# A change to a kernel

A Trainium2 kernel in raw Bass. Each change is traced through the code before it is run; then its result is given, and at the end why.

## The inputs

From the reference program:

~~~python
D_MODEL = 1024
BATCH = 1
SEQ = 512
DEPTH = 2
N_MIXERS = 2
N_A_LAYERS = (DEPTH + 1) // 2
N_B_LAYERS = DEPTH // 2
DA_HEADS = 8
DA_HEAD_DIM = 64
DA_V_DIM = 2 * DA_HEAD_DIM
Q_BLOCK = 128
REL_BUCKETS = 32
REL_MAX_EXACT = REL_BUCKETS // 2
REL_MAX_DIST = 128
SGU_CHUNK = 128
SGU_WIDTH = D_MODEL
SGU_GROUPS = 8
SGU_GROUP_DIM = SGU_WIDTH // SGU_GROUPS
D_FF = 2816
N_MOD = 9
EPS = 1e-6
NEG_INF = -1e30
DEPTH_2 = 1
N_HGRN_LAYERS = (DEPTH_2 + N_MIXERS - 1) // N_MIXERS
N_ATTN_LAYERS = (DEPTH_2 - 1 + N_MIXERS - 1) // N_MIXERS
HGRN_HEAD_DIM = 128
HGRN_HEADS = D_MODEL // HGRN_HEAD_DIM
HGRN_CHUNK = 64
ATTN_HEADS = 16
ATTN_HEAD_DIM = D_MODEL // ATTN_HEADS
DILATED_GROUPS = ((128, 1), (512, 4), (2048, 16))
N_GROUPS = len(DILATED_GROUPS)
ATTN_BLOCK = 128
MLP_HIDDEN = 4 * D_MODEL
NORM_EPS = 1e-6
_drawn_inputs = setup_inputs
def setup_inputs(seed=0):
    out = dict(first_inputs(seed))
    for name, value in second_inputs(seed + 1).items():
        if name != "x":
            out[name + "_2"] = value
    return out
def setup_inputs(seed=0):
    import zlib
    import numpy as np
    out = dict(_drawn_inputs(seed))
    spreads = {}
    factors = {'attn_q_norm': 3.355,
     'attn_k_norm': 4.014,
     'attn_lq2': 7.506,
     'attn_lk2': 5.257,
     'sgu_ln_g': 2.996,
     'sgu_ln_b': 8.0,
     'norm_mix_2': 3.493,
     'norm_mlp_2': 11.484,
     'norm_final_2': 8.091,
     'hgrn_out_norm_2': 14.789}
    for name, (base, spread) in spreads.items():
        noise = np.random.default_rng([zlib.crc32(name.encode()), seed]).standard_normal(out[name].shape)
        drawn = base * np.exp(spread * noise) if base else spread * noise
        out[name] = __import__('jax').numpy.asarray(drawn.astype(out[name].dtype))
    for name, factor in factors.items():
        out[name] = (out[name] * factor).astype(out[name].dtype)
    return out
~~~

## The kernel

This version passes the check below. Parts that the changes do not touch are left out, as marked.

~~~python
import math
from contextlib import ExitStack
import numpy as np
import concourse.bass as bass
from concourse import mybir
F32 = mybir.dt.float32
F32R = mybir.dt.float32r
I32 = mybir.dt.int32
ACT = mybir.ActivationFunctionType
ALU = mybir.AluOpType
P = 128
D = 1024
S = 512
DB = D // P
# ... lines 15 to 19 left out
TW = 256
KB = 8
# ... lines 22 to 24 left out
STRIP = S + P
NEG = -1e30
HS = S // 2
# ... lines 28 to 32 left out
V_LN = 256
# ... lines 34 to 39 left out
def shape_constants():
# ... lines 41 to 58 left out
    bucket = np.where(rel < exact, rel, np.minimum(large, BUCKETS - 1))
    bucket = np.where(rel < 0, BUCKETS, bucket)
# ... lines 61 to 73 stand in the diff
    pairs = op.nb // 2
# ... lines 75 to 85 stand in the diff
            k0 += nb * P
    def norm(layer, i):
        ops.append(Op("norm", gain=("gain", layer, i), shift=(layer, i),
                      pre=V_LN + 48 if layer == 1 and i == 0 else None))
    for layer in range(2):
# ... lines 91 to 93 left out
        if layer == 0:
            ops.append(Op("attn"))
            ops.append(Op("down", w="attn_w_o", layer=0, row=0, kb=8, gate=(layer, 1), last=True, early=7))
        else:
# ... lines 98 to 110 stand in the diff
    x, c, fin = 8, 0, 1
    down, ups = None, []
    for op, then in zip(ops, ops[1:]):
        op.then = then.kind
    for op in ops:
        op.t0, op.x0, op.n0, op.h0, op.v0, op.a0, op.c0 = t, x, n, h, v, a, c
# ... lines 117 to 138 left out
        elif op.kind in ("norm", "final"):
# ... lines 140 to 229 left out
HG_RESTS = 16
# ... lines 231 to 246 left out
        kind, j = HG_TILES[u // 2]
# ... lines 248 to 303 left out
def build_program(nc, ins, out):
    ops, T = make_plan()
    with ExitStack() as ctx:
        def sb(name, shape, dt=F32):
            return ctx.enter_context(nc.sbuf_tensor(name, shape, dt))
        def sem(name):
            return ctx.enter_context(nc.semaphore(name))
        x = sb("x", [P, DB * S])
        h_hi = sb("h_hi", [P, DB * S], F32R)
        h_lo = sb("h_lo", [P, DB * S], F32R)
        a_hi_t = sb("act_hi", [P, DB * S], F32R)
        a_lo_t = sb("act_lo", [P, DB * S], F32R)
# ... lines 316 to 322 stand in the diff
        rstd = sb("rstd", [P, S])
        ident = sb("ident", [P, P])
# ... lines 325 to 328 left out
        gain = sb("gain", [P, 2, 3, DB])
        half_gate = sb("half", [P, 2, 2, DB])
# ... lines 331 to 345 left out
        ps = [ctx.enter_context(nc.psum_tensor(f"bank{i}", [P, S], F32)) for i in range(8)]
        bias_rows = nc.dram_tensor("bias_rows", (HEADS, STRIP), F32).ap()
        bias_rep = nc.dram_tensor("bias_rep", (HEADS, P, STRIP), F32).ap()
# ... lines 349 to 392 left out
        hg_g = scr[:, 1024:2048].rearrange("p (h t) -> p h t", h=2)
        hg_f = scr[:, 2048:4096].rearrange("p (b t) -> p b t", b=2)
        hg_k = scr[:, 4096:6144].rearrange("p (b t) -> p b t", b=2)
# ... lines 396 to 401 stand in the diff
        w_hi = sem("w_hi")
        w_lo = sem("w_lo")
        w_rest = sem("w_rest")
        blk_mm = sem("blk_mm")
# ... lines 406 to 426 left out
        x_upd = sem("x_upd")
# ... lines 428 to 441 left out
        h_lo_s = sem("h_lo_s")
        act1 = sem("act1")
        v_done = sem("v_done")
        a_hi_s = sem("a_hi_s")
        a_lo_s = sem("a_lo_s")
        chain = sem("chain")
# ... lines 448 to 483 left out
        hg_far = sem("hg_far")
# ... lines 485 to 490 stand in the diff
        def shift_col(op, kb):
            layer, i = op.shift
# ... lines 493 to 500 left out
        def blk(t, n):
            return t[:, bass.ds(n * S, S)] if not isinstance(n, int) else t[:, n * S:(n + 1) * S]
        def bcast(ap, dims):
            return bass.AP(tensor=ap.tensor, offset=ap.offset, ap=[list(ap.ap[0])] + dims)
# ... lines 505 to 524 left out
        n_tiles = T
        tile_kb = [KB] * T
# ... lines 527 to 546 stand in the diff
            def weight(slot, t, src, kb=KB, skip_wait=False):
                if not skip_wait:
# ... lines 549 to 555 stand in the diff
                kb = s % 8
                sp.wait_ge(mod_ok, 1)
                if s >= 4:
                    sp.wait_ge(ada_ch, s - 3)
# ... lines 560 to 606 left out
            for op in ops:
# ... lines 608 to 629 left out
                elif op.kind in ("down", "upsq"):
                    kb = op.kb if op.kind == "down" else KB
                    row = op.row if op.kind == "down" else 0
                    col = op.col if op.kind == "upsq" else 0
                    w = tile_src(op.w, op.layer, row, kb)
                    for i in range(0, 2):
                        for s in range(2):
                            weight(s, op.t0 + 2 * i + s, w[:, :, bass.ds(i * 2 * TW + (col + s * TW), TW)], kb)
                            if op.t0 == mask_t0 and s == 1:
# ... lines 639 to 644 stand in the diff
                            if op.t0 == 8:
                                sp.wait_ge(bias_d, 16)
                                for hd in range(4 * i + 2 * s, 4 * i + 2 * s + 2):
                                    src = bass.AP(tensor=bias_rows.tensor, offset=hd * STRIP, ap=[[0, P], [1, STRIP]])
                                    sp.dma_start(bias_rep[hd], src).then_inc(bias_d, 16)
                elif op.kind == "attn":
                    w = tile_src("attn_w_qkv", 0, 0, KB)
                    for i in range(12):
                        if i == 2:
                            sp.wait_ge(x_upd, op.x0)
                            sp.wait_ge(bias_d, 16 * (1 + HEADS))
                            for hd in range(HEADS):
                                src = bass.AP(tensor=bias_rep.tensor, offset=hd * P * STRIP + P - 1,
# ... lines 658 to 672 left out
                elif op.kind == "final":
                    for tb in range(TB):
                        sp.wait_ge(fin_a, tb + 1)
                        sp.wait_ge(fin_c, tb + 1)
                        sp.dma_start(out[0, tb * P:(tb + 1) * P, :], fin_nat[:, tb, :]).then_inc(out_d, 16)
                    sp.wait_ge(out_d, 16 * TB)
# ... lines 679 to 687 stand in the diff
        def natural_out(act, op, dst, func, conv):
            for t in range(4):
                for tb in range(TB):
                    act.wait_ge(blk_mm, 2 * (op.t0 + t) + tb // 2 + 1)
# ... lines 692 to 694 left out
        def attn_act(act, op, conv, inverse_root):
            def unit_out(u):
                j, k = attn_unit(u)
                act.wait_ge(blk_mm, 2 * op.t0 + u + 1)
                bank = ps[u if u < 4 else u % 2]
# ... lines 700 to 757 left out
        def hgrn_act(act, op, conv, inverse_root):
# ... lines 759 to 783 left out
            for step in hgrn_sequence():
# ... lines 785 to 831 left out
                elif step[0] == "hn":
# ... lines 833 to 836 left out
                    act.copy(blk(a_hi_t, hd)[:, HS:S].rearrange("p (u t) -> p u t", u=2), turned(sq[:, b, HS:S]))\
                       .then_inc(a_hi_s, 1)
# ... lines 839 to 852 stand in the diff
                conv(slot, t0 + step * i)
            def square(n, kb, x_count, pre=None, npre=0):
                act.wait_ge(x_upd, x_count)
# ... lines 856 to 858 left out
                if pre is not None:
                    if kb >= 2:
                        act.wait_ge(pre_ssq_done, 5 * npre + max(1, kb - 2))
# ... lines 862 to 917 left out
            for op in ops:
                nxt = op.t0 + 2
                if op.kind in ("norm", "final"):
# ... lines 921 to 980 left out
                    if op.then != "attn":
# ... lines 982 to 998 stand in the diff
                                act.wait_ge(v_done, 4 * i + (op.v0 + m + 3))
                                act.activation(blk(a_hi_t, 4 * i + m), ps[m][:], ACT.Copy).then_inc(a_hi_s, 1)
# ... lines 1001 to 1088 left out
        def hgrn_dve(dve, op, link):
# ... lines 1090 to 1120 left out
            def keep(j, s):
# ... lines 1122 to 1128 left out
                else:
# ... lines 1130 to 1133 left out
                    src = bcast(ps[2 + s % 2][:], dims)
                    dve.copy_predicated(dst, mask.bitcast(I32), src).then_inc(hg_pc, 1)
                dve.wait_ge(hg_pc, 9 * j + 2 + s)
            for step in hgrn_sequence():
# ... lines 1138 to 1144 stand in the diff
                elif step[0] == "prep":
                    _, j, b = step
# ... lines 1147 to 1176 left out
        def _(dve):
            links = [0]
            def link(ins_):
                links[0] += 1
                ins_.then_inc(chain, 1)
                dve.wait_ge(chain, links[0])
# ... lines 1183 to 1352 left out
            link(dve.tensor_scalar(neg_lam, neg_lam, -LAMBDA_INIT, None, ALU.add))
            def scale_x(op, kbs):
# ... lines 1355 to 1362 stand in the diff
                        continue
                    x_half(late, 6, 1)
# ... lines 1365 to 1395 left out
                elif op.kind == "up":
                    for i in range(0, op.nb // 2):
                        if op.t0 == 0 and i == 1:
                            dve.wait_ge(bias_sb, 1)
# ... lines 1400 to 1421 stand in the diff
                                   .then_inc(v_done, 1)
                                dve.wait_ge(a_hi_s, 4 * i + (op.a0 + m + 1))
# ... lines 1424 to 1429 stand in the diff
                        xb = blk(x, nb)
                        acc = ps[nb if op.early and nb < 4 else 4 + nb % 2]
                        if op.gate:
                            ins_ = dve.scalar_tensor_tensor(xb, acc[:], gate_col(op, nb), xb, ALU.mult, ALU.add)
# ... lines 1434 to 1439 stand in the diff
                        ssq_add(op.n0, 5, op.pre, pres)
# ... lines 1441 to 1476 left out
                    def low(g):
                        dve.wait_ge(a_hi_s, op.a0 + g + 1)
                        dve.tensor_tensor(blk(a_lo_t, g), sq[:, g % 2, :], blk(a_hi_t, g).bitcast(F32),
                                          ALU.subtract).then_inc(a_lo_s, 1)
# ... lines 1481 to 1682 left out
        def _(pe):
            def product(dst, w_h, w_l, m_h, m_l, first, last):
                pe.matmul(dst, w_h, m_h, start=first, stop=False)
                pe.matmul(dst, w_h, m_l, start=False, stop=False)
                return pe.matmul(dst, w_l, m_h, start=False, stop=last)
            def w_half(t, hf):
# ... lines 1689 to 1699 stand in the diff
                for kb in range(kbs):
                    if tile is not None and kb % 4 == 0:
                        w_half(tile, kb // 4)
                    last = pe.matmul(dst, w_at(w_lo_t, t, kb, b * P, (b + 1) * P), blk(m_hi, kb),
                                     start=False, stop=kb == kbs - 1)
                last.then_inc(blk_mm, 1)
                if sums:
# ... lines 1707 to 1713 stand in the diff
                    pe.matmul(dst, w, blk(m_lo, kb), start=False, stop=False)
                if tile is not None:
                    w_half(tile, (k1 + 3) // 4 - 1)
                for kb in range(k0, k1):
# ... lines 1718 to 1723 stand in the diff
                        w_half(tile, 1)
                    tok = slice(kb * S + tb * P, kb * S + (tb + 1) * P)
                    pe.matmul(dst, h_hi[:, tok], w_at(w_hi_t, t, kb), start=kb == 0, stop=False)
                    pe.matmul(dst, h_hi[:, tok], w_at(w_lo_t, t, kb), start=False, stop=False)
                    last = pe.matmul(dst, h_lo[:, tok], w_at(w_hi_t, t, kb), start=False, stop=kb == KB - 1)
# ... lines 1729 to 1863 left out
            for grp, (c0, n) in enumerate(((0, 72), (128, 72), (V_LN, V_COLS - V_LN))):
                mm = pe.transpose(ps[1][:, c0:c0 + n], vrow[0:n, grp, :], ident[0:n, 0:n])
# ... lines 1866 to 1878 stand in the diff
                            pe.matmul(ps[6][0:HEADS, :], b_table, b_onehot[:, 0:S], start=True, stop=True)
                            pe.matmul(ps[5][0:HEADS, 0:P], b_table, b_onehot[:, S:STRIP], start=True, stop=True)\
# ... lines 1881 to 1883 left out
                        for s in range(2):
# ... lines 1885 to 1895 left out
                            for b in range(2):
                                if s == 0:
                                    pe.wait_ge(v_done, 2 * i + (op.v0 + b + 1))
                                elif 2 * i + op.a0 + b > 1:
                                    pe.wait_ge(a_lo_s, 2 * i + (op.a0 + b - 1))
# ... lines 1901 to 1909 stand in the diff
                                first_units(op, norm, npre - 1)
                                continue
                            for b in range(2):
                                pe.wait_ge(a_lo_s, 4 * i + (op.a0 + 2 * s + b - 3))
                                unit(ps[2 * s + b][:], t, b, h_hi, h_lo, tile=None if b else t)
                elif op.kind == "down":
                    a0 = op_operand(op)
                    for i in range(0, 2):
                        for s in range(2):
# ... lines 1919 to 1935 left out
                            if op.early and i == 0:
                                w_half(t, 1)
                                for kb in range(op.early, KB):
                                    pe.wait_ge(a_lo_s, a0 + kb + 1)
                                    for b in range(2):
                                        mm = unit_part(ps[2 * s + b][:], t, b, a_hi_t, a_lo_t, kb, kb + 1, KB)
                                        if kb == KB - 1:
                                            mm.then_inc(blk_mm, 1)
                                continue
# ... lines 1945 to 1950 stand in the diff
                                            pe.wait_ge(a_lo_s, a0 + kb + 1)
# ... lines 1952 to 1955 left out
                                for b in range(2):
                                    pe.wait_ge(a_lo_s, a0 + op.kb)
# ... lines 1958 to 2033 left out
~~~

## The check

Each version is built for the chip and then run in the instruction-level simulator with its race detector on. The run must end, and the outputs must be finite and agree with the reference within bounds. A version can fail by a data race, a semaphore race, a deadlock, NaN or inf, wrong values, a read of memory that it has not written, or a refusal by the build. The simulator fills memory that was never written with NaN and refuses most reads of bytes that still belong to an earlier tile.

## Change 1, to the kernel above

~~~diff
--- before.py
+++ after.py
@@ -61,13 +61,33 @@
     onehot = (np.arange(BUCKETS + 1)[:, None] == bucket[None, :]).astype(np.float32)
     return consts, onehot
 C_CAUSAL, C_FOLD, C_MASK = (2 + LEVELS) * P, (3 + LEVELS) * P, (3 + LEVELS) * P + 32
+PIECES = 7
+SUMS = {3: 1, 4: 3, 6: 5}
+class Tiles:
+    def __init__(self, ops, total):
+        self.seven = set()
+        for op in ops:
+            if op.kind in ("up", "upsq"):
+                self.seven |= set(range(op.t0 + op.std, op.t0 + op.nb))
+        rest0 = next(op.t0 for op in ops if op.kind == "hgrn") + 2
+        self.rest0 = rest0
+        self.pos, self.hi, self.lo, self.dv, self.mm, self.sv = [0], [0], [0], [0], [0], [0]
+        for t in range(total):
+            seven, dve = t in self.seven, rest0 <= t < rest0 + HG_RESTS
+            for table, step in ((self.pos, 7 if seven else 4), (self.hi, 7 if seven else 2),
+                                (self.lo, 5 if seven else 0 if dve else 2), (self.dv, 6 * seven),
+                                (self.mm, 6 * seven), (self.sv, int(seven))):
+                table.append(table[-1] + step)
+    def at(self, place):
+        t = next(t for t in range(len(self.pos) - 1) if self.pos[t + 1] > place)
+        return t, place - self.pos[t]
 class Op:
     def __init__(self, kind, wg=None, wu=None, w=None, layer=0, col=0, row=0, nb=0, kb=KB, ada=0, gate=None,
-                 gain=None, shift=None, last=False, pre=None, early=0):
+                 gain=None, shift=None, last=False, pre=None, early=0, std=None):
         self.kind, self.wg, self.wu, self.w, self.layer = kind, wg, wu, w, layer
         self.col, self.row, self.nb, self.kb, self.ada = col, row, nb, kb, ada
         self.gate, self.gain, self.shift, self.last, self.pre = gate, gain, shift, last, pre
-        self.early, self.then, self.groups = early, None, None
+        self.early, self.then, self.groups, self.std = early, None, None, std
 def ada_block(g):
     return (0, 2 + g) if g < 7 else (1, g - 7)
 def ada_steps(op, i):
@@ -75,11 +95,11 @@
     return range(op.c0 + op.ada * i // pairs, op.c0 + op.ada * (i + 1) // pairs)
 def make_plan():
     ops = []
-    def ffn(layer, which, gate, ada):
+    def ffn(layer, which, gate, ada, std=(8, 8, 6)):
         k0 = 0
         for g, nb in enumerate((8, 8, 6)):
             ops.append(Op("up", wg=f"{which}_wg", wu=f"{which}_wu", layer=layer, col=k0, nb=nb,
-                          ada=ada[g]))
+                          ada=ada[g], std=std[g]))
             if ada[g]:
                 ops.append(Op("adafin"))
             ops.append(Op("down", w=f"{which}_wd", layer=layer, row=k0, kb=nb, gate=(layer, gate), last=g == 2))
@@ -98,13 +118,16 @@
             ops.append(Op("sgu"))
             ops.append(Op("down", w="sgu_w_out", layer=0, row=0, kb=8, gate=(layer, 1), last=True))
         norm(layer, 2)
-        ffn(layer, "ffn2", 2, (8, 8, 8) if layer == 0 else (8, 0, 0))
+        if layer == 0:
+            ffn(layer, "ffn2", 2, (8, 16, 8))
+        else:
+            ffn(layer, "ffn2", 2, (0, 0, 0), (4, 0, 0))
     ops.append(Op("norm", gain=("vec", V_NORM2), shift=None, pre=V_LN + 56))
     ops.append(Op("hgrn"))
     ops.append(Op("down", w="hgrn_w_out_2", layer=0, row=0, kb=8, gate=None, last=True, early=6))
     ops.append(Op("norm", gain=("vec", V_NORM2 + 8), shift=None))
     for g in range(4):
-        ops.append(Op("upsq", w="mlp_w1_2", layer=0, col=g * D))
+        ops.append(Op("upsq", w="mlp_w1_2", layer=0, col=g * D, nb=4, std=4 if g == 0 else 0))
         ops.append(Op("down", w="mlp_w2_2", layer=0, row=g * D, kb=8, gate=None, last=g == 3))
     ops.append(Op("final", gain=("vec", V_NORM2 + 16)))
     t = x = n = h = v = a = c = 0
@@ -316,7 +339,10 @@
         w_raw = sb("w_raw", [P, 2, KB, TW])
         w_hi_t = sb("w_hi_t", [P, 4, 4, TW], F32R)
         w_lo_t = sb("w_lo_t", [P, 4, 4, TW], F32R)
+        scr_at = nc.sbuf_base
         scr = sb("scr", [P, 12288])
+        t_hi_t = nc.alloc_sbuf_tensor_at("t_hi_t", [P, 4, 4, HS], F32R, offset=scr_at)
+        t_lo_t = nc.alloc_sbuf_tensor_at("t_lo_t", [P, 4, 4, HS], F32R, offset=scr_at + 4 * 4096)
         hidden = sb("hidden", [P, 8 * S])
         sq = sb("sq", [P, 2, S])
         ssq = sb("ssq", [P, S])
@@ -396,6 +422,8 @@
         hg_q = scr[:, 6144:8192].rearrange("p (b t) -> p b t", b=2)
         hg_mask = scr[:, 8192:8192 + LEVELS * S].rearrange("p (l a n t) -> p l a n t", l=LEVELS, a=2, n=4)
         hg_both = scr[:, 11776:11776 + S]
+        t_y22, t_y12, t_r1, t_r2 = [scr[:, c:c + 1024].rearrange("p (k t) -> p k t", k=4)
+                                    for c in (8192, 9216, 10240, 11264)]
         hg_near = hidden[:, 0:2 * S]
         hg_far_p = hidden[:, 2 * S:8 * S]
         raw_in = [sem("raw_in0"), sem("raw_in1")]
@@ -485,6 +513,13 @@
         fin_t = sem("fin_t")
         fin_c = sem("fin_c")
         out_d = sem("out_d")
+        st_mm = sem("st_mm")
+        st_dv = sem("st_dv")
+        st_snap = sem("st_snap")
+        st_fin = sem("st_fin")
+        t_raw = sem("t_raw")
+        t_cast = sem("t_cast")
+        t_ok = sem("t_ok")
         def gain_col(op, kb):
             g = op.gain
             return gain[:, g[1], g[2], kb:kb + 1] if g[0] == "gain" else vec[:, g[1] + kb:g[1] + kb + 1]
@@ -527,20 +562,41 @@
         for op in ops:
             if op.kind == "down":
                 tile_kb[op.t0:op.t0 + 4] = [op.kb] * 4
-        rest0 = next(op.t0 for op in ops if op.kind == "hgrn") + 2
+        tiles = Tiles(ops, T)
+        rest0 = tiles.rest0
         def on_dve(t):
             return rest0 <= t < rest0 + HG_RESTS
-        def pool_tiles(t):
-            return t if t < rest0 else max(rest0, t - HG_RESTS)
         mask_t0 = next(op.t0 for op in ops if op.kind == "down" and op.layer == 1 and op.w == "ffn2_wd" and op.row)
         def half_rows(t, hf):
             return slice(4, tile_kb[t]) if hf else slice(0, 4)
         def half_at(t, hf):
-            return (2 * t + hf) % 4
+            return (tiles.pos[t] // 2 + hf) % 4
         def w_at(w, t, kb, c0=0, c1=TW):
             return w[:, half_at(t, kb // 4), kb % 4, c0:c1]
         def w_rows(w, t, k0, k1):
             return w[:, half_at(t, k0 // 4), k0 % 4:(k1 - 1) % 4 + 1]
+        w_hi_q = w_hi_t[:].rearrange("p a k n -> p (a k n)").rearrange("p (q k n) -> p q k n", q=8, k=4)
+        w_lo_q = w_lo_t[:].rearrange("p a k n -> p (a k n)").rearrange("p (q k n) -> p q k n", q=8, k=4)
+        def piece(w, t, j):
+            return w[:, (tiles.pos[t] + j) % 8]
+        def raw_quarter(t, n, k):
+            return w_raw[:, t % 2, 4 * k:4 * k + 4, n * P:(n + 1) * P]
+        def quarter_bank(i):
+            return ps[i][:].rearrange("p (k n) -> p k n", k=4)
+        def freed(eng, place):
+            if place < 0:
+                return
+            t, j = tiles.at(place)
+            if t in tiles.seven and j < 6:
+                eng.wait_ge(st_mm, tiles.mm[t] + j + 1)
+            else:
+                eng.wait_ge(blk_mm, 2 * (t + 1))
+        def seven_banks(s):
+            return (ps[1], ps[2], ps[3]) if s else (ps[0], ps[4], ps[5])
+        def snaps(s):
+            return [hidden[:, 1024 * s + 512 * r:1024 * s + 512 * r + 512] for r in range(2)]
+        def h_quarter(h, k, half):
+            return h[:].rearrange("p (k t) -> p k t", t=S)[:, 4 * k:4 * k + 4, half * HS:half * HS + HS]
         block = ctx.enter_context(nc.Block())
         @block.sync
         def _(sp):
@@ -549,7 +605,9 @@
                     if on_dve(t - 2):
                         sp.wait_ge(w_rest, 4 * (t - 1 - rest0))
                     else:
-                        sp.wait_ge(w_lo, 2 * pool_tiles(t - 1))
+                        sp.wait_ge(w_lo, tiles.lo[t - 1])
+                        if t - 2 in tiles.seven:
+                            sp.wait_ge(st_dv, tiles.dv[t - 1])
                 sp.dma_start(w_raw[:, slot, 0:kb, :], src).then_inc(raw_in[slot], 16)
             def ada_step(s):
                 layer, m = ada_block(s // 8)
@@ -639,6 +697,7 @@
                                 if i == 0:
                                     sp.wait_ge(sg_go, 8)
                                     sp.wait_ge(ada_red, 16)
+                                    sp.wait_ge(t_ok, 4)
                                 c0, c1 = (0, 4 * S) if i == 0 else (4 * S, LEVELS * S)
                                 sp.dma_start(scr[:, 8192 + c0:8192 + c1], ins["consts"][:, C_MASK + c0:C_MASK + c1])\
                                   .then_inc(mix_d, 16)
@@ -679,9 +738,18 @@
         @block.gpsimd
         def _(pool):
             for t in range(n_tiles):
+                if t in tiles.seven:
+                    pool.wait_ge(raw_in[t % 2], 16 * (t // 2 + 1))
+                    nc.gpsimd.tensor_tensor(raw_quarter(t, 1, 0), raw_quarter(t, 1, 0), raw_quarter(t, 1, 1), ALU.add)\
+                      .then_inc(w_lo, 1)
+                    for j, n, k in ((0, 0, 0), (1, 1, 0), (2, 1, 1), (5, 0, 1)):
+                        pool.wait_ge(w_hi, tiles.hi[t] + j + 1)
+                        nc.gpsimd.tensor_tensor(piece(w_lo_q, t, j), raw_quarter(t, n, k),
+                                                piece(w_hi_q, t, j).bitcast(F32), ALU.subtract).then_inc(w_lo, 1)
+                    continue
                 for hf in range(0 if on_dve(t) else 2):
                     k = half_rows(t, hf)
-                    pool.wait_ge(w_hi, 2 * t + hf + 1)
+                    pool.wait_ge(w_hi, tiles.hi[t] + hf + 1)
                     nc.gpsimd.tensor_tensor(w_rows(w_lo_t, t, k.start, k.stop), w_raw[:, t % 2, k],
                                             w_rows(w_hi_t, t, k.start, k.stop).bitcast(F32), ALU.subtract)\
                       .then_inc(w_lo, 1)
@@ -839,14 +907,104 @@
         @block.scalar
         def _(act):
             def conv_half(slot, t, hf):
+                if hf == 0 or t > 2 and tiles.at(tiles.pos[t] - 5)[0] in tiles.seven:
+                    freed(act, tiles.pos[t] + 2 * hf + 1 - 8)
                 if hf == 0:
-                    if t >= 2:
-                        act.wait_ge(blk_mm, 2 * (t - 1))
                     act.wait_ge(raw_in[slot], 16 * (t // 2 + 1))
                 k = half_rows(t, hf)
                 act.copy(w_rows(w_hi_t, t, k.start, k.stop), w_raw[:, slot, k]).then_inc(w_hi, 1)
+            def cast_piece(t, j):
+                freed(act, tiles.pos[t] + j - 8)
+                if j == 0:
+                    act.wait_ge(raw_in[t % 2], 16 * (t // 2 + 1))
+                elif j == 1:
+                    act.wait_ge(w_lo, tiles.lo[t] + 1)
+                elif j in SUMS:
+                    act.wait_ge(st_dv, tiles.dv[t] + SUMS[j])
+                src = (raw_quarter(t, 0, 0), raw_quarter(t, 1, 0), raw_quarter(t, 1, 1), quarter_bank(6),
+                       quarter_bank(7), raw_quarter(t, 0, 1), quarter_bank(6))[j]
+                act.copy(piece(w_hi_q, t, j), src).then_inc(w_hi, 1)
+            def snap(t, s, n):
+                a, bc, d = seven_banks(s)
+                row0, row1 = snaps(s)
+                act.wait_ge(st_mm, tiles.mm[t] + n + 1)
+                if n == 0:
+                    ins_ = act.copy(row0[:, 0:HS], a[:, 0:HS])
+                elif n == 1:
+                    ins_ = act.copy(row1[:, HS:S], bc[:, HS:S])
+                elif n == 2:
+                    ins_ = act.copy(row1[:, 0:HS], d[:, 0:HS])
+                else:
+                    ins_ = act.copy(row0[:, HS:S], a[:, 0:HS])
+                ins_.then_inc(st_snap, 1)
+            def seven_one(op, t, b):
+                i, s = (t - op.t0) // 2, (t - op.t0) % 2
+                if op.kind == "up" and s == 1:
+                    return
+                act.wait_ge(st_fin, 2 * tiles.sv[t] + b + 1)
+                if op.kind == "up":
+                    act.activation(blk(hidden, 4 + (2 * i + b) % 4), ps[4 + b][:], ACT.Silu).then_inc(act1, 1)
+                else:
+                    act.activation(blk(hidden, 4 + 2 * s + b), ps[4 - 2 * s + b][:], ACT.Relu).then_inc(act1, 1)
+            def seven_two(op, t, b):
+                i, s = (t - op.t0) // 2, (t - op.t0) % 2
+                if op.kind == "up" and s == 0:
+                    return
+                m = 2 * i + b if op.kind == "up" else 4 * i + 2 * s + b
+                act.wait_ge(v_done, m + (op.v0 + 3))
+                act.activation(blk(a_hi_t, m), ps[4 - 2 * s + b][:], ACT.Copy).then_inc(a_hi_s, 1)
+            def seven_act(op, t):
+                s, prev, more = (t - op.t0) % 2, t > op.t0 + op.std, t + 1 < op.t0 + op.nb
+                if more:
+                    cast_piece(t + 1, 0)
+                if prev:
+                    seven_one(op, t - 1, 0)
+                snap(t, s, 0)
+                if more:
+                    cast_piece(t + 1, 1)
+                else:
+                    conv_half((t + 1) % 2, t + 1, 0)
+                if prev:
+                    seven_one(op, t - 1, 1)
+                snap(t, s, 1)
+                if more:
+                    cast_piece(t + 1, 2)
+                if prev:
+                    seven_two(op, t - 1, 0)
+                snap(t, s, 2)
+                if more:
+                    cast_piece(t + 1, 3)
+                else:
+                    conv_half((t + 1) % 2, t + 1, 1)
+                if prev:
+                    seven_two(op, t - 1, 1)
+                snap(t, s, 3)
+                if more:
+                    cast_piece(t + 1, 4)
+                    cast_piece(t + 1, 5)
+                    cast_piece(t + 1, 6)
+                else:
+                    conv_half(t % 2, t + 2, 0)
+                    for b in range(2):
+                        seven_one(op, t, b)
+                    for b in range(2):
+                        seven_two(op, t, b)
+                    conv_half(t % 2, t + 2, 1)
+            def cast_t(n):
+                act.wait_ge(t_raw, t_stage[0] + n + 1)
+                act.copy(t_hi_t[:, n], (t_r1, t_r2, t_y12, t_r1)[n]).then_inc(t_cast, 1)
+                if n == 3:
+                    t_stage[0] += 4
+            t_stage = [0]
             def conv(slot, t):
-                if t < n_tiles:
+                if t in tiles.seven:
+                    if t - 1 not in tiles.seven:
+                        for j in range(4):
+                            cast_piece(t, j)
+                    else:
+                        for j in range(4, 7):
+                            cast_piece(t - 1, j)
+                elif t < n_tiles:
                     for hf in range(2):
                         conv_half(slot, t, hf)
             def conv_at(slot, t0, i, step):
@@ -982,17 +1140,35 @@
                         act.preload_act_table(ACT.Sigmoid if op.then == "hgrn" else ACT.Silu)
                 elif op.kind == "up":
                     for i in range(0, op.nb // 2):
+                        if 2 * i >= op.std:
+                            seven_act(op, op.t0 + 2 * i)
+                            seven_act(op, op.t0 + 2 * i + 1)
+                            continue
                         conv_at(0, nxt, i, 2)
+                        if 0 < op.std < op.nb:
+                            for n in (0, 1, 2) if i == 0 else (3,):
+                                cast_t(n)
                         for b in range(2):
                             act.wait_ge(blk_mm, 4 * i + (2 * (op.t0 + 1) + b + 1))
                             act.activation(blk(hidden, 4 + (2 * i + b) % 4), ps[b][:], ACT.Silu).then_inc(act1, 1)
                         for b in range(2):
+                            if 2 * i + 2 == op.std < op.nb:
+                                cast_piece(op.t0 + op.std, 4 + b)
                             act.wait_ge(v_done, 2 * i + (op.v0 + b + 3))
                             act.activation(blk(a_hi_t, 2 * i + b), ps[2 + b][:], ACT.Copy).then_inc(a_hi_s, 1)
-                        conv_at(1, nxt + 1, i, 2)
+                        if 2 * i + 2 == op.std < op.nb:
+                            cast_piece(op.t0 + op.std, 6)
+                        else:
+                            conv_at(1, nxt + 1, i, 2)
                 elif op.kind == "upsq":
                     for i in range(0, 2):
                         for s in range(2):
+                            if 2 * i + s >= op.std:
+                                seven_act(op, op.t0 + 2 * i + s)
+                                continue
+                            if i == 1:
+                                for n in (0, 1, 2) if s == 0 else (3,):
+                                    cast_t(n)
                             for m in (2 * s, 2 * s + 1):
                                 act.wait_ge(blk_mm, 4 * i + (2 * op.t0 + m + 1))
                                 act.activation(blk(hidden, 4 * i + m), ps[m][:], ACT.Relu).then_inc(act1, 1)
@@ -1138,7 +1314,7 @@
                 if step[0] == "rest":
                     _, i, q = step
                     t = op.t0 + i + 2
-                    dve.wait_ge(w_hi, 2 * t + q // 2 + 1)
+                    dve.wait_ge(w_hi, tiles.hi[t] + q // 2 + 1)
                     dve.tensor_tensor(w_rows(w_lo_t, t, 2 * q, 2 * q + 2), w_raw[:, t % 2, 2 * q:2 * q + 2],
                                       w_rows(w_hi_t, t, 2 * q, 2 * q + 2).bitcast(F32), ALU.subtract)\
                        .then_inc(w_rest, 1)
@@ -1355,8 +1531,107 @@
                 for kb in kbs:
                     dve.scalar_tensor_tensor(blk(x, kb), blk(x, kb), vec[:, op.pre + kb:op.pre + kb + 1],
                                              pre_rstd, ALU.mult, ALU.mult).then_inc(x_upd, 1)
+            def piece_sum(t, j):
+                if j == 3:
+                    dve.wait_ge(w_lo, tiles.lo[t] + 1)
+                    ins_ = dve.tensor_tensor(quarter_bank(6), raw_quarter(t, 1, 0), raw_quarter(t, 0, 0), ALU.subtract)
+                elif j == 4:
+                    ins_ = dve.tensor_tensor(quarter_bank(7), raw_quarter(t, 0, 1), quarter_bank(6), ALU.subtract)
+                else:
+                    ins_ = dve.tensor_tensor(quarter_bank(6), raw_quarter(t, 1, 1), quarter_bank(6), ALU.subtract)
+                ins_.then_inc(st_dv, 1)
+            def piece_low(t, j):
+                dve.wait_ge(w_hi, tiles.hi[t] + j + 1)
+                dve.tensor_tensor(piece(w_lo_q, t, j), quarter_bank(7 if j == 4 else 6), piece(w_hi_q, t, j).bitcast(F32),
+                                  ALU.subtract).then_inc(st_dv, 1)
+            def row_sum(t, s, r):
+                a, bc, d = seven_banks(s)
+                kept = snaps(s)[r]
+                dve.wait_ge(st_snap, 4 * tiles.sv[t] + 4)
+                if r == 0:
+                    dve.wait_ge(st_mm, tiles.mm[t] + 6)
+                    dve.tensor_tensor(bc[:], bc[:], kept, ALU.add).then_inc(st_fin, 1)
+                else:
+                    dve.wait_ge(blk_mm, 2 * (t + 1))
+                    dve.tensor_tensor(d[:].rearrange("p (h t) -> p h t", h=2), bcast(a[:, 0:HS], [[0, 2], [1, HS]]),
+                                      kept.rearrange("p (h t) -> p h t", h=2), ALU.add).then_inc(st_fin, 1)
+            def seven_mul(op, t, b):
+                i, s = (t - op.t0) // 2, (t - op.t0) % 2
+                if op.kind == "up" and s == 0:
+                    return
+                m = 2 * i + b if op.kind == "up" else 4 * i + 2 * s + b
+                bank = ps[4 - 2 * s + b]
+                dve.wait_ge(act1, op.v0 + m + 1)
+                dve.wait_ge(st_fin, 2 * tiles.sv[t] + b + 1)
+                dve.tensor_tensor(bank[:], blk(hidden, 4 + m % 4), bank[:], ALU.mult).then_inc(v_done, 1)
+            def seven_low(op, t, b):
+                i, s = (t - op.t0) // 2, (t - op.t0) % 2
+                if op.kind == "up" and s == 0:
+                    return
+                m = 2 * i + b if op.kind == "up" else 4 * i + 2 * s + b
+                dve.wait_ge(a_hi_s, op.a0 + m + 1)
+                dve.tensor_tensor(blk(a_lo_t, m), ps[4 - 2 * s + b][:], blk(a_hi_t, m).bitcast(F32), ALU.subtract)\
+                   .then_inc(a_lo_s, 1)
+            def seven_dve(op, t):
+                s, prev, more = (t - op.t0) % 2, t > op.t0 + op.std, t + 1 < op.t0 + op.nb
+                if prev:
+                    row_sum(t - 1, 1 - s, 1)
+                    seven_mul(op, t - 1, 0)
+                    seven_mul(op, t - 1, 1)
+                if more:
+                    piece_sum(t + 1, 3)
+                if prev:
+                    seven_low(op, t - 1, 0)
+                    seven_low(op, t - 1, 1)
+                if more:
+                    piece_low(t + 1, 3)
+                    piece_sum(t + 1, 4)
+                    piece_low(t + 1, 4)
+                    piece_sum(t + 1, 6)
+                row_sum(t, s, 0)
+                if more:
+                    piece_low(t + 1, 6)
+                else:
+                    row_sum(t, s, 1)
+                    for b in range(2):
+                        seven_mul(op, t, b)
+                    for b in range(2):
+                        seven_low(op, t, b)
+            def t_step(op, n):
+                def plus(dst, a, b, op_):
+                    return dve.tensor_tensor(dst, a, b, op_)
+                def both(k, half):
+                    return h_quarter(h_hi.bitcast(F32), k, half), h_quarter(h_lo.bitcast(F32), k, half)
+                def low(i, raw):
+                    dve.wait_ge(t_cast, t_stage[0] + i + 1)
+                    dve.tensor_tensor(t_lo_t[:, i], raw, t_hi_t[:, i].bitcast(F32), ALU.subtract).then_inc(t_ok, 1)
+                if n == 0:
+                    dve.wait_ge(h_lo_s, op.h0)
+                    hi, lo = both(1, 1)
+                    link(plus(t_y22, hi, lo, ALU.add))
+                    hi, lo = both(0, 1)
+                    link(plus(t_y12, hi, lo, ALU.add))
+                    hi, lo = both(0, 0)
+                    link(plus(t_r1, t_y12, hi, ALU.subtract))
+                elif n == 1:
+                    hi, lo = both(0, 0)
+                    plus(t_r1, t_r1, lo, ALU.subtract).then_inc(t_raw, 1)
+                    dve.wait_ge(t_raw, t_stage[0] + 1)
+                    plus(t_r2, t_y22, t_r1, ALU.subtract).then_inc(t_raw, 1)
+                    plus(t_y12, t_y22, t_y12, ALU.subtract).then_inc(t_raw, 1)
+                elif n == 2:
+                    hi, lo = both(1, 0)
+                    low(0, t_r1)
+                    link(plus(t_r1, hi, t_r2, ALU.subtract))
+                    plus(t_r1, t_r1, lo, ALU.add).then_inc(t_raw, 1)
+                else:
+                    low(1, t_r2)
+                    low(2, t_y12)
+                    low(3, t_r1)
+                    t_stage[0] += 4
+            t_stage = [0]
             pres, pre_norm = 0, None
-            for op in ops:
+            for op, after in zip(ops, ops[1:] + [None]):
                 if op.kind == "norm":
                     late = op.down
                     if late is None:
@@ -1400,22 +1675,42 @@
                             dve.tensor_scalar(b_strip[:, 0:S], ps[6][0:HEADS, :], -1.0, None, ALU.mult)
                             dve.tensor_scalar(b_strip[:, S:STRIP], ps[5][0:HEADS, 0:P], -1.0, None, ALU.mult)\
                                .then_inc(bias_sb, 1)
+                        if 2 * i >= op.std:
+                            seven_dve(op, op.t0 + 2 * i)
+                            seven_dve(op, op.t0 + 2 * i + 1)
+                            continue
                         for s in ada_steps(op, i) if op.ada else ():
                             ada_step(s)
+                        if 0 < op.std < op.nb:
+                            for n in (0, 1, 2) if i == 0 else (3,):
+                                t_step(op, n)
+                        turn = 2 * i + 2 == op.std < op.nb
+                        if turn:
+                            piece_sum(op.t0 + op.std, 3)
+                            piece_low(op.t0 + op.std, 3)
+                            piece_sum(op.t0 + op.std, 4)
                         for b in range(2):
                             dve.wait_ge(act1, 2 * i + (op.v0 + b + 1))
                             dve.wait_ge(blk_mm, 4 * i + (2 * (op.t0 + 1) + b + 1))
                             dve.tensor_tensor(ps[2 + b][:], blk(hidden, 4 + (2 * i + b) % 4), ps[2 + b][:],
                                               ALU.mult).then_inc(v_done, 1)
+                        if turn:
+                            piece_low(op.t0 + op.std, 4)
+                            piece_sum(op.t0 + op.std, 6)
                         for b in range(2):
                             dve.wait_ge(a_hi_s, 2 * i + (op.a0 + b + 1))
                             dve.tensor_tensor(blk(a_lo_t, 2 * i + b), ps[2 + b][:],
                                               blk(a_hi_t, 2 * i + b).bitcast(F32), ALU.subtract).then_inc(a_lo_s, 1)
+                        if turn:
+                            piece_low(op.t0 + op.std, 6)
                         if pre_norm and op.t0 == pre_norm.t0:
                             scale_x(pre_norm, range(3 * i, min(3 * i + 3, DB)))
                 elif op.kind == "upsq":
                     for i in range(0, 2):
                         for s in range(2):
+                            if 2 * i + s >= op.std:
+                                seven_dve(op, op.t0 + 2 * i + s)
+                                continue
                             for m in (2 * s, 2 * s + 1):
                                 dve.wait_ge(act1, 4 * i + (op.v0 + m + 1))
                                 dve.tensor_tensor(ps[m][:], blk(hidden, 4 * i + m), ps[m][:], ALU.mult)\
@@ -1424,6 +1719,7 @@
                                 dve.tensor_tensor(blk(a_lo_t, 4 * i + m), ps[m][:],
                                                   blk(a_hi_t, 4 * i + m).bitcast(F32), ALU.subtract)\
                                    .then_inc(a_lo_s, 1)
+                            t_step(op, 2 * i + s)
                 elif op.kind == "down":
                     for nb in range(6 if op.last else DB):
                         dve.wait_ge(blk_mm, 2 * op.t0 + nb + 1)
@@ -1434,6 +1730,14 @@
                         else:
                             ins_ = dve.tensor_tensor(xb, acc[:], xb, ALU.add)
                         ins_.then_inc(x_upd, 1)
+                        if nb == 5 and after.std == 0:
+                            piece_sum(after.t0, 3)
+                            piece_low(after.t0, 3)
+                            piece_sum(after.t0, 4)
+                        if nb == 7 and after.std == 0:
+                            piece_low(after.t0, 4)
+                            piece_sum(after.t0, 6)
+                            piece_low(after.t0, 6)
                         if op.last and nb:
                             ssq_add(op.n0, nb - 1, op.pre, pres)
                     if op.last:
@@ -1689,11 +1993,11 @@
                 if on_dve(t):
                     pe.wait_ge(w_rest, 4 * (t - rest0) + 2 * hf + 2)
                 else:
-                    pe.wait_ge(w_lo, 2 * pool_tiles(t) + hf + 1)
+                    pe.wait_ge(w_lo, tiles.lo[t] + hf + 1)
             def unit(dst, t, b, m_hi, m_lo, kbs=KB, wait_k=None, tile=None, sums=None):
                 for kb in range(kbs):
                     if tile is not None and kb % 4 == 0:
-                        pe.wait_ge(w_hi, 2 * tile + kb // 4 + 1)
+                        pe.wait_ge(w_hi, tiles.hi[tile] + kb // 4 + 1)
                     w = w_at(w_hi_t, t, kb, b * P, (b + 1) * P)
                     pe.matmul(dst, w, blk(m_hi, kb), start=kb == 0, stop=False)
                     pe.matmul(dst, w, blk(m_lo, kb), start=False, stop=False)
@@ -1707,7 +2011,7 @@
                     ada_sums(sums)
             def unit_part(dst, t, b, m_hi, m_lo, k0, k1, kbs, tile=None):
                 if tile is not None:
-                    pe.wait_ge(w_hi, 2 * tile + (k1 + 3) // 4)
+                    pe.wait_ge(w_hi, tiles.hi[tile] + (k1 + 3) // 4)
                 for kb in range(k0, k1):
                     w = w_at(w_hi_t, t, kb, b * P, (b + 1) * P)
                     pe.matmul(dst, w, blk(m_hi, kb), start=kb == 0, stop=False)
@@ -1718,6 +2022,44 @@
                     last = pe.matmul(dst, w_at(w_lo_t, t, kb, b * P, (b + 1) * P), blk(m_hi, kb),
                                      start=False, stop=kb == kbs - 1)
                 return last
+            def seven_tile(t, s, ready, clear):
+                a, bc, d = seven_banks(s)
+                low, high = slice(0, HS), slice(HS, S)
+                pe.wait_ge(st_fin, 2 * tiles.sv[t] - 2 * (t - 1 in tiles.seven))
+                for j in range(PIECES):
+                    if j in (0, 1, 2, 5):
+                        pe.wait_ge(w_lo, tiles.lo[t] + (2, 3, 4, 0, 0, 5)[j])
+                    else:
+                        pe.wait_ge(st_dv, tiles.dv[t] + SUMS[j] + 1)
+                    if j < 3:
+                        clear(j)
+                    elif j == 3:
+                        pe.wait_ge(st_snap, 4 * tiles.sv[t] + 1)
+                    elif j == 4:
+                        pe.wait_ge(st_snap, 4 * tiles.sv[t] + 2)
+                    elif j == 6:
+                        pe.wait_ge(st_snap, 4 * tiles.sv[t] + 4)
+                    if j == 1 and ready:
+                        pe.wait_ge(t_ok, ready)
+                    dst = (a[:, low], bc[:, high], d[:, low], a[:, low], bc[:, high], bc[:, low], a[:, low])[j]
+                    turned_ = {1: 0, 3: 1, 6: 2, 2: 3}
+                    if j in turned_:
+                        m_hi = [t_hi_t[:, turned_[j], kb] for kb in range(4)]
+                        m_lo = [t_lo_t[:, turned_[j], kb] for kb in range(4)]
+                    else:
+                        k0, cols = {0: (0, low), 4: (4, high), 5: (4, low)}[j]
+                        m_hi = [blk(h_hi, k0 + kb)[:, cols] for kb in range(4)]
+                        m_lo = [blk(h_lo, k0 + kb)[:, cols] for kb in range(4)]
+                    w_h, w_l = piece(w_hi_q, t, j), piece(w_lo_q, t, j)
+                    for kb in range(4):
+                        pe.matmul(dst, w_h[:, kb], m_hi[kb], start=j < 3 and kb == 0, stop=False, skip_group_check=True)
+                        pe.matmul(dst, w_h[:, kb], m_lo[kb], start=False, stop=False, skip_group_check=True)
+                    for kb in range(4):
+                        mm = pe.matmul(dst, w_l[:, kb], m_hi[kb], start=False, stop=kb == 3, skip_group_check=True)
+                    if j < 6:
+                        mm.then_inc(st_mm, 1)
+                    else:
+                        mm.then_inc(blk_mm, 2)
             def v_part(dst, t, tb, tile=None):
                 for kb in range(KB):
                     if tile is not None and kb == 4:
@@ -1866,13 +2208,33 @@
             mm.then_inc(init_p, 1)
             pe.wait_ge(ada_dv_ok, 2 * KB)
             first_sums(ada_b_acc, 8, 8).then_inc(ada_mm, 1)
-            norm, npre = None, 0
+            norm, npre, t_stage, last_up = None, 0, 0, None
             for op in ops:
                 if op.kind == "norm":
                     norm = op
                     npre += op.pre is not None
                 elif op.kind == "up":
+                    prior, last_up = last_up, op
                     for i in range(0, op.nb // 2):
+                        if 2 * i >= op.std:
+                            for s in range(2):
+                                def clear(j):
+                                    if s == 1:
+                                        if j == 0:
+                                            pe.wait_ge(act1, op.v0 + 2 * i)
+                                        else:
+                                            pe.wait_ge(a_lo_s, op.a0 + 2 * i + j - 2)
+                                    elif i == 0:
+                                        if j:
+                                            pe.wait_ge(x_upd, op.x0 + j - 2)
+                                    elif j == 0:
+                                        pe.wait_ge(act1, op.v0 + 2 * i - 1)
+                                    else:
+                                        pe.wait_ge(act1, op.v0 + 2 * i + j - 2)
+                                if op.std == 2 * i + s:
+                                    t_stage += 4 * (op.std > 0)
+                                seven_tile(op.t0 + 2 * i + s, s, t_stage, clear)
+                            continue
                         if op.t0 == 0 and i == 1:
                             pe.wait_ge(pat_in, 16 * 2)
                             pe.wait_ge(small_in, 16 * 10)
@@ -1901,9 +2263,24 @@
                                 unit(ps[2 * s + b][:], t, b, h_hi, h_lo, tile=None if b else t,
                                      sums=op if op.ada and s == b == 1 and i == op.nb // 2 - 1 else None)
                 elif op.kind == "upsq":
+                    last_up = op
+                    if op.col == D:
+                        t_stage += 4
                     for i in range(0, 2):
                         for s in range(2):
                             t = op.t0 + 2 * i + s
+                            if 2 * i + s >= op.std:
+                                def clear(j):
+                                    if j == 0:
+                                        return
+                                    if s == 1:
+                                        pe.wait_ge(a_lo_s, op.a0 + 4 * i + j - 2)
+                                    elif i == 0:
+                                        pe.wait_ge(x_upd, op.x0 + j - 2)
+                                    else:
+                                        pe.wait_ge(a_lo_s, op.a0 + j)
+                                seven_tile(t, s, t_stage, clear)
+                                continue
                             if i == s == 0 and op.col == 0:
                                 w_half(t, 0)
                                 pe.wait_ge(v_done, op.v0)
@@ -1945,6 +2322,11 @@
                             if i == s == 0:
                                 w_half(t, 0)
                                 for b in range(2):
+                                    if t - 1 in tiles.seven:
+                                        if last_up.kind == "up":
+                                            pe.wait_ge(act1, last_up.v0 + last_up.nb - 1 + b)
+                                        else:
+                                            pe.wait_ge(a_lo_s, a0 + 5 + b)
                                     pe.wait_ge(x_upd, op.x0 + b - 1)
                                     for kb in range(op.kb - 2):
                                         if b == 0:
~~~

### Trace

**1. The hunks, in order.**
- `Tiles`, `SUMS`, `std`: tables for piece slots and for the counts of `w_hi`, `w_lo`, `st_dv`, `st_mm`, `st_fin`.
- Plan: ada split of ffn2 becomes (8,16,8) and (0,0,0). Layer 1 ffn2 gets std (4,0,0); upsq gets nb=4 and std 4,0,0,0.
- `t_hi_t`, `t_lo_t` alias `scr` columns 0..8191; `t_y22`, `t_y12`, `t_r1`, `t_r2` are `scr` 8192..12287.
- Seven new semaphores; piece, quarter, `freed` and bank helpers.
- SP: new waits on `st_dv` and on `t_ok`.
- Pool: in-place quarter sum and four low pieces.
- ACT: `cast_piece`, `snap`, `seven_*`, `cast_t`, a changed `conv`, and the up/upsq loops.
- DVE: `piece_sum`, `piece_low`, `row_sum`, `seven_*`, `t_step`, and calls in up, upsq and down.
- PE: `seven_tile`, `clear` waits, and waits before a down.

**2. Do the slot tables stay aligned for halves?** A seven tile takes 7 places, so a half needs an even `pos`. Seven tiles come in runs of 4 (28 places), 8 (56), 6 (42) and 4 per upsq, all even. `half_at` uses `pos // 2`, which is exact at every standard tile.

**3. Space and aliases.** `t_hi_t` is 4·4·256 floats = 16384 bytes, and `t_lo_t` starts at `scr_at + 4 * 4096` = +16384. Both end at float 8192, below `t_y22`. The mask load into `scr` 8192 follows `sp.wait_ge(t_ok, 4)`. No other allocation grows.

**4. The algebra.** Call the weight quarters A11 (n0,k0), A12 (n0,k1), A21 (n1,k0), A22 (n1,k1). Pieces 1, 3, 4, 6 are A21+A22, S2=S1−A11, A12−S2 and A22−S2. The turned operands are B12−B11, B22−T1, B22−B12 and B21−T2. Bank a gathers P1, then P1+P6, then +P7. `row_sum` r=0 gives P1+P2 and P1+P6+P5+P3; r=1 gives U3−P4 and U3+P5. Those are the four output quarters. Product 5 has no start flag, but product 1's start cleared the whole bank's bits, so it overwrites, as the Trainium skill's PSUM page states.

**5. Operand rules.** Each DVE piece step reads at most one PSUM tensor: `quarter_bank(6)` with a raw quarter or with a `w_hi` piece. `row_sum` pairs one bank with `kept` in SBUF. Pool touches only `w_raw` and the `w_lo` and `w_hi` pieces, all SBUF. These are legal.

**6. Steady ring of two seven tiles.** For tile t+1 `cast_piece` j frees place p+j−1. Piece 1 needs `st_mm` of t's product 0, already waited for by `snap(t, s, 0)`. Piece 6 needs product 5, and PE reaches that after snaps 1 and 2. `cast_piece` 3 needs `piece_sum(t + 1, 3)`, which DVE issues before `seven_low`; ACT's `seven_two(..., 1)` comes after that cast. The order has no cycle here.

**7. Entry after a down (std 0).** ACT's cast 3 of the first seven tile needs `piece_sum(after.t0, 3)`, issued after nb=5. That needs `blk_mm` of nb=5, and tile t0+2 supplies it. Cast 4 needs the place of tile t0+3; DVE has issued sum 4 before nb=6. The printed waits leave no cycle.

**8. The entry with std 4 in layer 1: ACT.** Here `op.nb`=8 and `op.std`=4, and the first seven tile is t0+4.

At i=0, `conv_at(0, nxt, 0, 2)` converts t0+2, a standard tile. Then `for n in (0, 1, 2) if i == 0 else (3,): cast_t(n)` raises `t_cast` to 3.

At i=1 ACT first runs `conv_at(0, nxt, i, 2)`, that is `conv(slot, t0 + step * i)` with nxt=t0+2, so tile t0+4. It is in `tiles.seven` and t0+3 is not. So `for j in range(4): cast_piece(t, j)` runs. At j=3 the branch `elif j in SUMS: act.wait_ge(st_dv, tiles.dv[t] + SUMS[j])` waits for `st_dv` ≥ 0+1, since this is the first seven tile of the program. Only after that does ACT reach `cast_t(3)`.

**9. The same point on DVE.** Does DVE raise `st_dv` before it needs ACT?

At i=0 DVE runs `t_step` 0, 1, 2. `low(0, t_r1)` waits for `t_cast` ≥ 1, met by ACT's first trip.

At i=1 the order is: `t_step(op, 3)`, and only then `turn = 2 * i + 2 == op.std < op.nb` followed by `piece_sum(op.t0 + op.std, 3)`. Inside step 3, `low(1, t_r2)` waits for `t_cast` ≥ 2 and `low(2, t_y12)` for ≥ 3, both met. `low(3, t_r1)` waits for `t_stage[0] + i + 1` = 0+3+1 = 4. The fourth increment is `cast_t(3)`, which ACT has not issued.

**10. Is there another source for either count?** `st_dv` is raised only in `piece_sum` and `piece_low`. Other callers are `seven_dve`, later on the same queue, and the down branch under `after.std == 0`, whose `after` is never this op. `t_cast` is raised only in `cast_t`. ACT's calls for the upsq phase come much later. So ACT waits at cast 3 for DVE's sum, and DVE waits at `low(3)` for ACT's cast. The Trainium skill says the ScalarE and VectorE queues are strict FIFO, so neither can pass its head. The cycle closes on every schedule.

**11. Does the upsq entry share it?** For col 0 std equals nb, so that op has no seven tile, and ACT issues cast 3 at the head of tile (1,1). DVE calls `t_step(op, 3)` after that tile's work. The following down's sums come later still. No cycle there, so the fault is peculiar to the up op.

**12. A second suspicion at i=0.** In `t_step` 2, `plus(t_r1, hi, t_r2, ALU.subtract)` reads `t_r2`, whose writer raised `t_raw` to 2. The only wait in between is `t_cast` ≥ 1, and cast 0 waited for `t_raw` ≥ 1 only. No semaphore orders this read after that write. Two DVE instructions (the `t_y12` subtraction and `low(0)`) stand between, and the skill's VectorE page reports that one intervening DVE op removed the stale read on the chip. Whether the race detector objects is not decided by the printed lines.

**13. Remaining places.** PE's `clear` waits for std 4: bank 0 needs `act1` ≥ v0+3 (Silu of m=2), and bank 2 needs `a_lo_s` ≥ a0+3; both name the last readers. Before the down, banks 4 and 5 wait for `act1` ≥ v0+nb−1+b, the last Silu pair. The handling of 16 ada steps per op is left out and is not guessed at.

**14. Weighing.** The certain fault is the cycle at i=1 of layer 1's first ffn2 up: ACT at `st_dv` ≥ 1, DVE at `t_cast` ≥ 4. The unsynchronised `t_r2` read comes slightly earlier but is only a possible complaint. The forecast is that the run stops with engines waiting on each other.

Verdict before the run: it deadlocks (chance of passing: 3 in 100).

### Result

The version failed with a data race.

~~~text
RaceCondition: Single-core race (core 0)
READ(scr) without proper synchronization with prior op WRITE(scr) which is DVE instruction #1010, but this READ is only synchronized with DVE instructions through #1009.
Prior Instruction I-7578 : DVE TensorTensor wait:S[t_raw]>=1 out=[dt.float32@scr_set+11264:[[12288, 128], [1, 1024]]] in=[dt.float32@scr_set+8192:[[12288, 128], [1, 1024]], dt.float32@scr_set+10240:[[12288, 128], [1, 1024]]] op=AluOpType.subtract  update:S[t_raw]++1
Current Instruction I-7582 : DVE TensorTensor out=[dt.float32@scr_set+10240:[[12288, 128], [1, 1024]]] in=[dt.float32@h_hi_set+2048:[[4096, 128], [512, 4], [1, 256]], dt.float32@scr_set+11264:[[12288, 128], [1, 1024]]] op=AluOpType.subtract  update:S[chain]++1
~~~

## Trying a fix

Step 12 found it: #1010 (I-7578) writes `t_r2` at 11264 and I-7582 reads it in `t_step` 2, synchronized only through #1009. A `t_raw` wait on DVE must cover that write. The cycle of steps 8 to 10 needs `cast_t(3)` ahead of the piece casts.

~~~diff
--- before.py
+++ after.py
@@ -1145,8 +1145,8 @@
                             seven_act(op, op.t0 + 2 * i + 1)
                             continue
-                        conv_at(0, nxt, i, 2)
                         if 0 < op.std < op.nb:
                             for n in (0, 1, 2) if i == 0 else (3,):
                                 cast_t(n)
+                        conv_at(0, nxt, i, 2)
                         for b in range(2):
                             act.wait_ge(blk_mm, 4 * i + (2 * (op.t0 + 1) + b + 1))
@@ -1623,4 +1623,5 @@
                     hi, lo = both(1, 0)
                     low(0, t_r1)
+                    dve.wait_ge(t_raw, t_stage[0] + 3)
                     link(plus(t_r1, hi, t_r2, ALU.subtract))
                     plus(t_r1, t_r1, lo, ALU.add).then_inc(t_raw, 1)
~~~

Step 1 issues exactly three `t_raw` increments before the new wait, so it is always met and covers `t_r2` and `t_y12`. On ACT, `cast_t(3)` then needs only `t_raw` 4, raised by DVE at i=0, so `low(3, t_r1)` finishes and `piece_sum` can follow. The early casts need nothing from the weight conversion. The main risk is a race or wrong count in the seven-product tiles, which have not yet run; their printed waits appear consistent. Chance of passing: 72 in 100.

The patched version failed with a data race.

~~~text
RaceCondition: Single-core race (core 0)
WRITE(scr) without proper synchronization with prior op READ(scr) which is DVE instruction #1012, but this WRITE is only synchronized with DVE instructions through #1011.
Prior Instruction I-7581 : DVE TensorTensor wait:S[t_cast]>=1 out=[dt.float32r@t_lo_t_50_set:[[4096, 128], [1, 1024]]] in=[dt.float32@scr_set+10240:[[12288, 128], [1, 1024]], dt.float32@t_hi_t_49_set:[[4096, 128], [1, 1024]]] op=AluOpType.subtract  update:S[t_ok]++1
Current Instruction I-7583 : DVE TensorTensor wait:S[t_raw]>=3 out=[dt.float32@scr_set+10240:[[12288, 128], [1, 1024]]] in=[dt.float32@h_hi_set+2048:[[4096, 128], [512, 4], [1, 256]], dt.float32@scr_set+11264:[[12288, 128], [1, 1024]]] op=AluOpType.subtract  update:S[chain]++1
~~~

### A second try, on top of the first

The first fault is gone: `t_raw` >= 3 orders the read of `t_r2`, and the run stopped one instruction later, short of the reordered casts. The patch fell short of a hazard on the same lines. I-7581, DVE #1012, is `low(0, t_r1)`, which reads `t_r1` at 10240 and raises `t_ok`. I-7583 overwrites `t_r1` while synchronized only through #1011, so the detector also demands a wait for write after read on one engine. The repair waits for `t_ok` >= `t_stage[0] + 1`. The same slip stands in `piece_sum(t, 3)`: it overwrites bank 6, which `piece_low(t - 1, 6)` read last. No wait before it counts that tile's sixth `st_dv`. Waiting there for `tiles.dv[t]` covers every earlier piece step.

~~~diff
--- before.py
+++ after.py
@@ -1535,4 +1535,5 @@
                 if j == 3:
                     dve.wait_ge(w_lo, tiles.lo[t] + 1)
+                    dve.wait_ge(st_dv, tiles.dv[t])
                     ins_ = dve.tensor_tensor(quarter_bank(6), raw_quarter(t, 1, 0), raw_quarter(t, 0, 0), ALU.subtract)
                 elif j == 4:
@@ -1624,4 +1625,5 @@
                     low(0, t_r1)
                     dve.wait_ge(t_raw, t_stage[0] + 3)
+                    dve.wait_ge(t_ok, t_stage[0] + 1)
                     link(plus(t_r1, hi, t_r2, ALU.subtract))
                     plus(t_r1, t_r1, lo, ALU.add).then_inc(t_raw, 1)
~~~

Both new waits count only increments that DVE has already issued, so neither can block. They order the rewrite of `t_r1` after `low(0)` and each new bank 6 sum after the last low piece. Within a tile, the `w_hi` waits of `piece_low` cover the earlier bank reads, because the ACT casts waited for `st_dv`. The remaining risk is another unordered reuse in the seven-product tiles, or wrong values, since none of those tiles has run yet. Chance of passing: 72 in 100.

The patched version passed the check.

The run confirms that no race or hang is left for the check; it was not run on a chip. The added waits order accesses to which only the check objects; the moved `cast_t(3)` also removes the cycle of steps 8 to 10. The bank 6 wait was not tested alone. At i=0, the casts needlessly precede `conv_at(0, nxt, i, 2)`. "Stopped one instruction later" is false: both messages stop at the same `t_r1` subtraction. "Short of the reordered casts" holds only for i=1; cast 0 had run.

## Why change 1 failed

The deciding rule is the detector's: a DVE read of bytes that DVE wrote, and equally a DVE write over bytes that DVE read, needs a wait or an explicit drain that covers the earlier instruction. The lines are new, so nothing protected them before; the `link` and `t_raw` waits around them do not cover these two pairs.

The checker is stricter than the measurements: the Trainium skill's VectorE page says one intervening DVE op removed the stale read on trn2, and two stand between the write of `t_r2` and its read. It also says that AWS's compiler wants a semaphore for such a dependence.

On a chip. Only the checker objects to this; by the code and the pages no harm to the result on a chip follows (not run).

The trace in hindsight. Step 12 found the exact pair and the missing count, then left it open: "Whether the race detector objects is not decided by the printed lines." It did not name the second hazard of the same line, the overwrite of `t_r1` after `low(0, t_r1)` has read it. Step 14 ranked the read below the cycle as "only a possible complaint", so its forecast and the verdict named a deadlock where the run reported a race. Two slips decided nothing. In step 3 only `t_lo_t` ends at float 8192, while `t_hi_t` ends at 4096. In step 5 `piece_low(t, 4)` reads `quarter_bank(7)`, not bank 6, still one PSUM tensor.

The printed code pointed the other way. Step 0 of `t_step` puts `link` after each result, and step 1 waits for its own `t_raw` before the same engine reads `t_r1`. The uncovered read sits at i=0, before the i=1 cycle, so it is met first.

Steps 8 to 10 hold on recount. That hang was not run, because the race stopped the simulator first. The patched version does not have it: `cast_t(3)` now precedes `conv_at(0, nxt, i, 2)` at i=1.

To carry over. In raw Bass code that chains results through scratch on one engine, check for each read that some wait, direct or through another engine, or an explicit drain covers that very write, and for each overwrite that one covers the last read; a wait for the preceding count does not, and this detector accepts neither queue order nor intervening instructions instead.
